# Meta-key handling in the attention value stage: zero-padded value rows, full-width probability transposes, and a rescheduled last-block meta transpose and copy-out

A Trainium2 kernel in raw Bass, reviewed for correctness before it was run.

## The reference

~~~python
import math
import jax, jax.numpy as jnp
from jax import lax
import numpy as np
D_MODEL = 1024
BATCH = 1
SEQ = 512
DEPTH = 1
N_META = 16
BLOCK = 128
ROPE_THETA = 10000.0
EPS = 1e-6
A_HEADS = 4
A_HEAD_DIM = 64
A_V_DIM = 2 * A_HEAD_DIM
A_QK_WIDTH = A_HEADS * 2 * A_HEAD_DIM
A_OUT = A_HEADS * A_V_DIM
B_HEADS = 8
B_HEAD_DIM = 64
B_OUT = B_HEADS * B_HEAD_DIM
IDX_HEADS = 8
IDX_DIM = 64
IDX_ROPE_DIM = 32
TOPK_CAP = 256
PEER_HEADS = 8
N_KEYS = 128
N_EXPERTS = N_KEYS * N_KEYS
PEER_KEY_DIM = 128
PEER_HALF = PEER_KEY_DIM // 2
PEER_TOPK = 16
SPLIT_SIZES = (
    A_QK_WIDTH, A_QK_WIDTH, A_OUT,
    B_OUT, B_HEAD_DIM, B_HEAD_DIM,
    IDX_HEADS * IDX_DIM, IDX_DIM, IDX_HEADS,
    D_MODEL, D_MODEL,
)
IN_WIDTH = int(sum(SPLIT_SIZES))
SPLIT_POINTS = tuple(int(v) for v in np.cumsum(SPLIT_SIZES)[:-1])
kernel_name = "hybrid_diffattn_dsa_peer_block"
def rms_norm(x, gain):
    xf = x.astype(jnp.float32)
    y = xf * lax.rsqrt(jnp.mean(xf * xf, axis=-1, keepdims=True) + EPS)
    return (y * gain.astype(jnp.float32)).astype(x.dtype)
def rope_tables(t_len, dim):
    inv = ROPE_THETA ** (-jnp.arange(0, dim, 2, dtype=jnp.float32) / dim)
    ang = jnp.arange(t_len, dtype=jnp.float32)[:, None] * inv[None, :]
    return jnp.cos(ang), jnp.sin(ang)
def apply_rope(x, cos, sin):
    half = x.shape[-1] // 2
    x1, x2 = x[..., :half], x[..., half:]
    c = cos[None, :, None, :].astype(x.dtype)
    s = sin[None, :, None, :].astype(x.dtype)
    return jnp.concatenate([x1 * c - x2 * s, x2 * c + x1 * s], axis=-1)
def masked_softmax(scores, mask):
    s = jnp.where(mask, scores.astype(jnp.float32), -jnp.inf)
    return jax.nn.softmax(s, axis=-1)
def diff_attention(q1, q2, k1, k2, v, lam):
    bsz, t_len, n_h, dv = v.shape
    n_blocks = t_len // BLOCK
    scale = A_HEAD_DIM ** -0.5
    key_pos = jnp.arange(t_len)
    def one_block(i):
        start = i * BLOCK
        qb1 = lax.dynamic_slice_in_dim(q1, start, BLOCK, axis=1)
        qb2 = lax.dynamic_slice_in_dim(q2, start, BLOCK, axis=1)
        causal = key_pos[None, :] <= (start + jnp.arange(BLOCK))[:, None]
        p1 = masked_softmax(jnp.einsum('bqhd,bkhd->bhqk', qb1, k1) * scale, causal)
        p2 = masked_softmax(jnp.einsum('bqhd,bkhd->bhqk', qb2, k2) * scale, causal)
        return jnp.einsum('bhqk,bkhd->bqhd', (p1 - lam * p2).astype(v.dtype), v)
    out = lax.map(one_block, jnp.arange(n_blocks))
    return out.transpose(1, 0, 2, 3, 4).reshape(bsz, t_len, n_h, dv)
def dsa_attention(q, k, v, iq, ik, iw, k_sel):
    bsz, t_len, n_h, d = q.shape
    n_blocks = t_len // BLOCK
    scale = B_HEAD_DIM ** -0.5
    key_pos = jnp.arange(t_len)
    def one_block(i):
        start = i * BLOCK
        qpos = start + jnp.arange(BLOCK)
        qb = lax.dynamic_slice_in_dim(q, start, BLOCK, axis=1)
        iqb = lax.dynamic_slice_in_dim(iq, start, BLOCK, axis=1)
        iwb = lax.dynamic_slice_in_dim(iw, start, BLOCK, axis=1)
        causal = key_pos[None, :] <= qpos[:, None]
        logits = jax.nn.relu(jnp.einsum('bqhd,bkd->bqhk', iqb, ik))
        index_score = jnp.einsum('bqh,bqhk->bqk', iwb, logits)
        index_score = jnp.where(causal[None], index_score.astype(jnp.float32), -jnp.inf)
        _, top_idx = lax.top_k(index_score, k_sel)
        valid = top_idx <= qpos[None, :, None]
        flat = top_idx.reshape(bsz, BLOCK * k_sel)[..., None]
        ks = jnp.take_along_axis(k, flat, axis=1).reshape(bsz, BLOCK, k_sel, d)
        vs = jnp.take_along_axis(v, flat, axis=1).reshape(bsz, BLOCK, k_sel, d)
        p = masked_softmax(jnp.einsum('bqhd,bqkd->bqhk', qb, ks) * scale, valid[:, :, None, :])
        return jnp.einsum('bqhk,bqkd->bqhd', p.astype(v.dtype), vs)
    out = lax.map(one_block, jnp.arange(n_blocks))
    return out.transpose(1, 0, 2, 3, 4).reshape(bsz, t_len, n_h, d)
def peer_ffn(xn, w_query, sub_keys, u, v):
    n_tok, d_model = xn.shape
    def one_block(xb):
        q = (xb @ w_query).reshape(BLOCK, PEER_HEADS, 2, PEER_HALF)
        s = jnp.einsum('thcd,hckd->thck', q, sub_keys)
        s1, i1 = lax.top_k(s[:, :, 0], PEER_TOPK)
        s2, i2 = lax.top_k(s[:, :, 1], PEER_TOPK)
        cand_s = (s1[..., :, None] + s2[..., None, :]).reshape(BLOCK, PEER_HEADS, PEER_TOPK * PEER_TOPK)
        cand_i = (i1[..., :, None] * N_KEYS + i2[..., None, :]).reshape(BLOCK, PEER_HEADS, PEER_TOPK * PEER_TOPK)
        top_s, top_c = lax.top_k(cand_s, PEER_TOPK)
        expert = jnp.take_along_axis(cand_i, top_c, axis=-1)
        g = jax.nn.softmax(top_s.astype(jnp.float32), axis=-1).astype(xb.dtype)
        ue = jnp.take(u, expert, axis=0)
        ve = jnp.take(v, expert, axis=0)
        act = jax.nn.gelu(jnp.einsum('thkd,td->thk', ue, xb), approximate=False)
        return jnp.einsum('thk,thkd->td', g * act, ve)
    out = lax.map(one_block, xn.reshape(n_tok // BLOCK, BLOCK, d_model))
    return out.reshape(n_tok, d_model)
def setup_inputs(seed: int = 0) -> dict:
    key = jax.random.key(seed)
    ks = jax.random.split(key, 24)
    f32 = jnp.float32
    def nrm(k, shape, scale):
        return jax.random.normal(k, shape, f32) * scale
    def gain(k, shape):
        return 1.0 + 0.02 * jax.random.normal(k, shape, f32)
    return {
        "x": nrm(ks[0], (BATCH, SEQ, D_MODEL), 1.0),
        "meta_tokens": nrm(ks[1], (N_META, D_MODEL), 1.0),
        "mix_norm_gain": gain(ks[2], (DEPTH, D_MODEL)),
        "w_in": nrm(ks[3], (DEPTH, D_MODEL, IN_WIDTH), D_MODEL ** -0.5),
        "a_q_norm_gain": gain(ks[4], (DEPTH, A_HEAD_DIM)),
        "a_k_norm_gain": gain(ks[5], (DEPTH, A_HEAD_DIM)),
        "a_lambda_q1": nrm(ks[6], (DEPTH, A_HEAD_DIM), 0.1),
        "a_lambda_k1": nrm(ks[7], (DEPTH, A_HEAD_DIM), 0.1),
        "a_lambda_q2": nrm(ks[8], (DEPTH, A_HEAD_DIM), 0.1),
        "a_lambda_k2": nrm(ks[9], (DEPTH, A_HEAD_DIM), 0.1),
        "a_subln_gain": gain(ks[10], (DEPTH, A_V_DIM)),
        "w_branch_a": nrm(ks[11], (DEPTH, A_OUT, D_MODEL), A_OUT ** -0.5),
        "b_q_norm_gain": gain(ks[12], (DEPTH, B_HEAD_DIM)),
        "b_k_norm_gain": gain(ks[13], (DEPTH, B_HEAD_DIM)),
        "w_branch_b": nrm(ks[14], (DEPTH, B_OUT, D_MODEL), B_OUT ** -0.5),
        "w_out": nrm(ks[15], (DEPTH, D_MODEL, D_MODEL), D_MODEL ** -0.5),
        "ffn_norm_gain": gain(ks[16], (DEPTH, D_MODEL)),
        "peer_w_query": nrm(ks[17], (DEPTH, D_MODEL, PEER_HEADS * PEER_KEY_DIM), D_MODEL ** -0.5),
        "peer_sub_keys": nrm(ks[18], (DEPTH, PEER_HEADS, 2, N_KEYS, PEER_HALF), PEER_HALF ** -0.5),
        "peer_u": nrm(ks[19], (DEPTH, N_EXPERTS, D_MODEL), D_MODEL ** -0.5),
        "peer_v": nrm(ks[20], (DEPTH, N_EXPERTS, D_MODEL), (PEER_HEADS * PEER_TOPK) ** -0.5),
    }
def reference(x, meta_tokens, mix_norm_gain, w_in, a_q_norm_gain, a_k_norm_gain,
              a_lambda_q1, a_lambda_k1, a_lambda_q2, a_lambda_k2, a_subln_gain, w_branch_a,
              b_q_norm_gain, b_k_norm_gain, w_branch_b, w_out, ffn_norm_gain,
              peer_w_query, peer_sub_keys, peer_u, peer_v):
    bsz, seq, d_model = x.shape
    t_real = N_META + seq
    t_pad = ((t_real + BLOCK - 1) // BLOCK) * BLOCK
    k_sel = min(TOPK_CAP, seq // 4)
    meta = jnp.broadcast_to(meta_tokens.astype(x.dtype)[None], (bsz, N_META, d_model))
    pad = jnp.zeros((bsz, t_pad - t_real, d_model), x.dtype)
    h = jnp.concatenate([meta, x, pad], axis=1)
    cos, sin = rope_tables(t_pad, A_HEAD_DIM)
    icos, isin = rope_tables(t_pad, IDX_ROPE_DIM)
    for layer in range(DEPTH):
        lambda_init = 0.8 - 0.6 * math.exp(-0.3 * layer)
        xn = rms_norm(h, mix_norm_gain[layer])
        proj = xn @ w_in[layer]
        aq, ak, av, bq, bk, bv, iq, ik, iw, gate_a, gate_b = jnp.split(proj, SPLIT_POINTS, axis=-1)
        aq = apply_rope(rms_norm(aq.reshape(bsz, t_pad, 2 * A_HEADS, A_HEAD_DIM), a_q_norm_gain[layer]), cos, sin)
        ak = apply_rope(rms_norm(ak.reshape(bsz, t_pad, 2 * A_HEADS, A_HEAD_DIM), a_k_norm_gain[layer]), cos, sin)
        aq = aq.reshape(bsz, t_pad, A_HEADS, 2, A_HEAD_DIM)
        ak = ak.reshape(bsz, t_pad, A_HEADS, 2, A_HEAD_DIM)
        av = av.reshape(bsz, t_pad, A_HEADS, A_V_DIM)
        lam = (jnp.exp(jnp.sum(a_lambda_q1[layer].astype(jnp.float32) * a_lambda_k1[layer].astype(jnp.float32)))
               - jnp.exp(jnp.sum(a_lambda_q2[layer].astype(jnp.float32) * a_lambda_k2[layer].astype(jnp.float32)))
               + lambda_init)
        a_out = diff_attention(aq[..., 0, :], aq[..., 1, :], ak[..., 0, :], ak[..., 1, :], av, lam)
        a_out = rms_norm(a_out, a_subln_gain[layer]) * (1.0 - lambda_init)
        y_a = a_out.reshape(bsz, t_pad, A_OUT) @ w_branch_a[layer]
        bq = apply_rope(rms_norm(bq.reshape(bsz, t_pad, B_HEADS, B_HEAD_DIM), b_q_norm_gain[layer]), cos, sin)
        bk = apply_rope(rms_norm(bk.reshape(bsz, t_pad, 1, B_HEAD_DIM), b_k_norm_gain[layer]), cos, sin)[:, :, 0]
        iq = iq.reshape(bsz, t_pad, IDX_HEADS, IDX_DIM)
        iq = jnp.concatenate([apply_rope(iq[..., :IDX_ROPE_DIM], icos, isin), iq[..., IDX_ROPE_DIM:]], axis=-1)
        ik = ik[:, :, None, :]
        ik = jnp.concatenate([apply_rope(ik[..., :IDX_ROPE_DIM], icos, isin), ik[..., IDX_ROPE_DIM:]], axis=-1)[:, :, 0]
        iw = iw * (IDX_HEADS ** -0.5 * IDX_DIM ** -0.5)
        b_out = dsa_attention(bq, bk, bv, iq, ik, iw, k_sel)
        y_b = b_out.reshape(bsz, t_pad, B_OUT) @ w_branch_b[layer]
        mixed = jax.nn.sigmoid(gate_a) * y_a + jax.nn.sigmoid(gate_b) * y_b
        h = h + mixed @ w_out[layer]
        hn = rms_norm(h, ffn_norm_gain[layer]).reshape(bsz * t_pad, d_model)
        h = h + peer_ffn(hn, peer_w_query[layer], peer_sub_keys[layer], peer_u[layer], peer_v[layer]).reshape(bsz, t_pad, d_model)
    return h[:, N_META:N_META + seq]
_drawn_inputs = setup_inputs
def setup_inputs(seed=0):
    import zlib
    import numpy as np
    out = dict(_drawn_inputs(seed))
    spreads = {}
    factors = {'mix_norm_gain': 3.172,
     'a_q_norm_gain': 6.84,
     'a_k_norm_gain': 5.882,
     'a_lambda_q1': 5.029,
     'a_lambda_k2': 8.0,
     'a_subln_gain': 5.698,
     'b_q_norm_gain': 8.0,
     'b_k_norm_gain': 8.0,
     'ffn_norm_gain': 22.271}
    for name, (base, spread) in spreads.items():
        noise = np.random.default_rng([zlib.crc32(name.encode()), seed]).standard_normal(out[name].shape)
        drawn = base * np.exp(spread * noise) if base else spread * noise
        out[name] = __import__('jax').numpy.asarray(drawn.astype(out[name].dtype))
    for name, factor in factors.items():
        out[name] = (out[name] * factor).astype(out[name].dtype)
    return out
~~~

## The kernel before

This version passed the check below.

Parts that the change does not touch are left out, as marked.

~~~python
import concourse.bass as bass
from concourse import mybir
F32 = mybir.dt.float32
F32R = mybir.dt.float32r
BF16 = mybir.dt.bfloat16
I32 = mybir.dt.int32
U32 = mybir.dt.uint32
ALU = mybir.AluOpType
ACT = mybir.ActivationFunctionType
X = mybir.AxisListType.X
P = 128
D = 1024
DC = D // P
SEQ = 512
NT = SEQ // P
META = 16
KEYS = META + SEQ
EPS = 1e-6
HEAD = 64
WIDE = 512
GROUPS = WIDE // HEAD
SMALL = 3 * HEAD + 8
A_HEADS = 4
B_HEADS = 8
IDX_HEADS = 8
IDX_ROPE = 32
TOPK = SEQ // 4
LAMBDA_INIT = 0.2
PEER_HEADS = 8
PEER_TOPK = 16
N_KEYS = 128
PEER_HALF = 64
PICKS = PEER_HEADS * PEER_TOPK
ROWS = [(a, PEER_TOPK // (a + 1)) for a in range(PEER_TOPK)]
CANDS = sum(n for _, n in ROWS)
MASKED = -1e30
UNSEEN = -1e38
TAKEN = -3e38
CHUNKS = ["ak", "small", "av", "aq", "gate", "iq", "gate", "bq", "gate", "gate"]
WITH_META = ("ak", "small", "av")
ROTATED = ("ak", "small", "aq", "iq", "bq")
STEPS = [(c, kind, i) for c, kind in enumerate(CHUNKS)
         for i in range(NT + (kind in WITH_META))]
ROT_STEPS = [n for n, (_, kind, _) in enumerate(STEPS) if kind in ROTATED]
IN_BANK = ("ak", "aq", "iq", "bq")
TAKEN_BY_ACT = [sum(kind != "iq" for _, kind, _ in STEPS[:n + 1]) for n in range(len(STEPS))]
PIECES = 2
PK = DC // PIECES
SLOTS = [(c, kind, part, i) for c, kind in enumerate(CHUNKS) for part in range(PIECES)
         for i in range(NT + (kind in WITH_META))]
EVACUATE = []
# ... lines 52 to 54 left out
TURN = []
for _n in ROT_STEPS:
    TURN.append(max([EVACUATE[_n] + 3] + [t + 1 for t in TURN[-1:]]))
LAST_SLOT = max(TURN[-1] + 2, EVACUATE[-1] + 1)
STEP_BANKS = (0, 1, 4, 5, 6, 7)
FIRST_KEYS = META + P
INDEX_GROUPS = ((0, 3), (3, 6), (6, 8))
INDEX_SLOTS = (TURN[-1] + 2, TURN[-1] + 2, TURN[-1] + 4)
ROUNDS = TOPK // 8
BASE = 16896
TOP = 228288
ROW = 4 * D
# ... lines 67 to 74 left out
def place_shared(nc, m):
# ... lines 76 to 118 left out
    m.psum = nc.alloc_psum_tensor("psum", [P, 8 * 512], F32)
# ... lines 120 to 147 left out
def project(nc, m, d):
# ... lines 149 to 185 left out
    x_loaded = [nc.alloc_semaphore(f"x_loaded{i}") for i in range(NT + 1)]
    consts = nc.alloc_semaphore("consts")
    mix_loaded = nc.alloc_semaphore("mix_loaded")
    w_loaded = [nc.alloc_semaphore(f"w_loaded{k}") for k in range(3)]
    pool_consts = nc.alloc_semaphore("pool_consts")
    keys_zeroed = nc.alloc_semaphore("keys_zeroed")
    squared = nc.alloc_semaphore("squared")
    ms_ready = nc.alloc_semaphore("ms_ready")
    root_ready = nc.alloc_semaphore("root_ready")
    lam_dots = nc.alloc_semaphore("lam_dots")
    lam_exps = nc.alloc_semaphore("lam_exps")
    xn_ready = nc.alloc_semaphore("xn_ready")
    xn_turned = nc.alloc_semaphore("xn_turned")
    gained_x = nc.alloc_semaphore("gained_x")
    x_high = nc.alloc_semaphore("x_high")
    x_low = nc.alloc_semaphore("x_low")
    w_high = nc.alloc_semaphore("w_in_high")
    w_low = nc.alloc_semaphore("w_in_low")
    multiplied = nc.alloc_semaphore("multiplied")
    evacuated = nc.alloc_semaphore("evacuated")
    head_ms = nc.alloc_semaphore("head_ms")
    head_root = nc.alloc_semaphore("head_root")
    rotated = nc.alloc_semaphore("rotated")
    turned = nc.alloc_semaphore("turned")
    turned_out = nc.alloc_semaphore("turned_out")
    first_scored = nc.alloc_semaphore("first_scored")
    first_used = nc.alloc_semaphore("first_used")
    dve_order = nc.alloc_semaphore("dve_order_a")
    pool_order = nc.alloc_semaphore("pool_order_a")
    N_CONSTS = 4 + 1 + 1 + 4 + 4
    N_PIECES = PIECES * len(CHUNKS)
# ... lines 217 to 228 left out
    with nc.Block() as block:
        @block.sync
        def _(sp):
# ... lines 232 to 245 left out
            sp.dma_start(m.subln[:], bc(d.a_subln_gain)).then_inc(consts, 16)
            for g, s in enumerate((d.a_q_norm_gain, d.a_k_norm_gain, d.b_q_norm_gain, d.b_k_norm_gain)):
                sp.dma_start(gains[:, g], bc(s)).then_inc(consts, 16)
            for g, s in enumerate((d.a_lambda_q1, d.a_lambda_q2, d.a_lambda_k1, d.a_lambda_k2)):
                sp.dma_start(lams[:, g], bc(s)).then_inc(consts, 16)
            for n in range(2, N_PIECES):
                if n >= 3:
                    sp.wait_ge(multiplied, piece_slots(n - 3))
                load_weights(n)
        @block.gpsimd
        def _(pool):
            link = chain(pool, pool_order)
            link(nc.gpsimd.memset(m.ident[:], 0.0))
            link(nc.gpsimd.memset(m.tri[:], 0.0))
            link(nc.gpsimd.affine_select(out=m.ident[:], in_=m.ident[:], compare_op=ALU.not_equal, fill=1.0,
                                         base=0, pattern=[[-1, P]], channel_multiplier=1))
            link(nc.gpsimd.affine_select(out=m.tri[:], in_=m.tri[:], compare_op=ALU.is_ge, fill=UNSEEN,
                                         base=0, pattern=[[-1, P]], channel_multiplier=1))
            nc.gpsimd.iota(iota_i[:], pattern=[[1, P]], base=0, channel_multiplier=0).then_inc(pool_consts, 1)
            nc.gpsimd.memset(m.akT[:], 0.0)
            nc.gpsimd.memset(m.bkT[:], 0.0)
            nc.gpsimd.memset(m.ikT[:], 0.0).then_inc(keys_zeroed, 1)
            for n in range(N_PIECES):
                w = width_of(n)
                pool.wait_ge(w_high, n + 1)
                nc.gpsimd.tensor_tensor(wlo[:, n % 3, :, 0:w], wraw[:, n % 3, :, 0:w], whi[n % 2][:, :, 0:w].bitcast(F32),
                                        ALU.subtract).then_inc(w_low, 1)
        @block.vector
        def _(dve):
            step = chain(dve, dve_order)
            step(nc.vector.memset(sums[:], 1.0))
            dve.wait_ge(pool_consts, 1)
            nc.vector.tensor_copy(m.ident_b[:], m.ident[:])
            nc.vector.tensor_scalar(m.tri_b[:], m.tri[:], MASKED / UNSEEN, None, ALU.mult)
            nc.vector.tensor_copy(m.iota[:], iota_i[:])
# ... lines 281 to 335 left out
                nc.vector.tensor_tensor(a, x[:, :, 0:2 * half], bcast(c, 1, heads), ALU.mult)
                nc.vector.tensor_tensor(b[:, :, 0:half], x[:, :, half:2 * half], bcast(s[:, 0:half], 1, heads), ALU.mult)
                step(nc.vector.tensor_tensor(b[:, :, half:], x[:, :, 0:half], bcast(s[:, half:], 1, heads), ALU.mult))
                return nc.vector.tensor_tensor(out, a, b, ALU.add)
            def head_scale(sq, heads, k):
                r = sq.shape[0]
                step(nc.vector.tensor_reduce(ms[0:r, 0:heads], sq, X, ALU.add))
                nc.vector.tensor_scalar(ms[0:r, 0:heads], ms[0:r, 0:heads], 1.0 / HEAD, EPS,
                                        ALU.mult, ALU.add).then_inc(head_ms, 1)
                dve.wait_ge(head_root, k)
                inverse_root(nc, step, inv[0:r, 0:heads], root[0:r, 0:heads], ms[0:r, 0:heads])
            roots = 0
            for q, n in enumerate(ROT_STEPS):
                _, kind, i = STEPS[n]
                r = rows_of(i)
                if kind == "iq":
                    dve.wait_ge(multiplied, step_slots(n))
                else:
                    dve.wait_ge(evacuated, TAKEN_BY_ACT[n])
                if q >= 1:
                    dve.wait_ge(rotated, q)
                if q >= 2:
                    dve.wait_ge(turned, q - 1)
                x = raw[0:r, q % 2]
                out = rot[0:r, q % 2]
                if kind == "small":
                    bk = x[:, 0:HEAD].rearrange("p (h w) -> p h w", h=1)
                    ik = x[:, 2 * HEAD:3 * HEAD].rearrange("p (h w) -> p h w", h=1)
                    o = out[:, 0:4 * HEAD].rearrange("p (h w) -> p h w", h=4)
                    roots += 1
                    sq = part[0:r, 0, 0:HEAD].rearrange("p (h w) -> p h w", h=1)
                    step(nc.vector.tensor_tensor(sq, bk, bk, ALU.mult))
                    head_scale(sq, 1, roots)
                    cg, sg = gained["bk"]
                    step(rotate(o[:, 0:1], bk, cg[0:r, i], sg[0:r, i], HEAD // 2))
                    step(nc.vector.tensor_scalar(o[:, 0], o[:, 0], inv[0:r, 0:1], None, ALU.mult))
                    step(rotate(o[:, 2:3, 0:IDX_ROPE], ik, icos[0:r, i], isin[0:r, i], IDX_ROPE // 2))
                    step(nc.vector.tensor_copy(o[:, 2, IDX_ROPE:], ik[:, 0, IDX_ROPE:]))
                    nc.vector.tensor_copy(m.bv[0:r, i], x[:, HEAD:2 * HEAD])
                    if i < NT:
                        nc.vector.tensor_scalar(m.iw[:, i], x[:, 3 * HEAD:SMALL], IDX_HEADS ** -0.5 * HEAD ** -0.5,
                                                None, ALU.mult)
                    nc.vector.tensor_copy(o[:, 1], o[:, 0])
# ... lines 379 to 390 left out
                step(nc.vector.tensor_tensor(xh, xh, bcast(inv[0:r, 0:GROUPS], 2, HEAD), ALU.mult))
                rotate_in_bank(oh, xh, cg[0:r, i], sg[0:r, i], HEAD // 2).then_inc(rotated, 1)
            for h in range(IDX_HEADS):
                dve.wait_ge(first_used, 1 + sum(hi <= h for _, hi in INDEX_GROUPS))
# ... lines 395 to 407 left out
        def _(act):
# ... lines 409 to 420 left out
            def split_weights(n):
# ... lines 422 to 424 left out
                w = width_of(n)
                nc.scalar.copy(whi[n % 2][:, :, 0:w], wraw[:, n % 3, :, 0:w]).then_inc(w_high, 1)
            split_weights(0)
            for i in range(NT + 1):
                lo = columns_of(i)
                act.wait_ge(gained_x, i + 1)
                nc.scalar.copy(xTh[:, :, lo:lo + rows_of(i)], scratch_of(i)).then_inc(x_high, 1)
            act.wait_ge(xn_turned, NT + 1)
            split_weights(1)
            act.wait_ge(lam_dots, 1)
            nc.scalar.activation(lam2[:], lam2[:], ACT.Exp).then_inc(lam_exps, 1)
            act.wait_ge(keys_zeroed, 1)
            def turn_out(q):
                _, kind, i = STEPS[ROT_STEPS[q]]
# ... lines 439 to 452 left out
                else:
                    dst = m.iqT[:, :, i * P:i * P + r] if kind == "iq" else m.abqT[:, i, int(kind == "bq")]
                    nc.scalar.copy(dst, ps).then_inc(turned_out, 1)
            def evacuate(n):
                c, kind, i = STEPS[n]
# ... lines 458 to 462 left out
                if kind in ROTATED:
# ... lines 464 to 468 left out
                    if kind == "small":
                        nc.scalar.copy(raw[0:r, q % 2, 0:SMALL], ps[:, 0:SMALL]).then_inc(evacuated, 1)
                    else:
                        nc.scalar.activation(raw[0:r, q % 2], ps, ACT.Square).then_inc(evacuated, 1)
# ... lines 473 to 476 left out
                elif kind == "av":
                    nc.scalar.copy(m.av[0:r, i], ps).then_inc(evacuated, 1)
                else:
                    g = CHUNKS[:c].count("gate")
                    nc.scalar.activation(m.gates[:, i, g * WIDE:(g + 1) * WIDE], ps, ACT.Sigmoid).then_inc(evacuated, 1)
            for slot in range(LAST_SLOT):
# ... lines 483 to 493 left out
                for k, (lo, hi) in enumerate(INDEX_GROUPS):
                    if INDEX_SLOTS[k] + 1 == slot:
                        act.wait_ge(first_scored, k + 1)
                        if k == 0:
                            act.wait_ge(rotated, len(ROT_STEPS))
                        nc.scalar.activation(first_relu[:, lo:hi].rearrange("p h k -> p (h k)"),
                                             bank(m, 2 + k % 2)[:, 0:(hi - lo) * FIRST_KEYS], ACT.Relu
                                             ).then_inc(first_used, 1)
        @block.tensor
        def _(pe):
# ... lines 504 to 524 left out
            for slot in range(LAST_SLOT):
                if slot < NT:
                    turn_x(slot + 1)
                if slot < len(SLOTS):
# ... lines 529 to 543 left out
                    for k in range(PK):
                        xh, xl = (t[:, part * PK + k, lo:lo + P] for t in (xTh, xTl))
                        wh = whi[piece % 2][:, k, 0:w]
                        wl = wlo[:, piece % 3, k, 0:w]
                        nc.tensor.matmul(ps, xh, wh, start=(part == 0 and k == 0), stop=False)
                        nc.tensor.matmul(ps, xh, wl, start=False, stop=False)
                        last = nc.tensor.matmul(ps, xl, wh, start=False, stop=(part == PIECES - 1 and k == PK - 1))
                    last.then_inc(multiplied, 1)
                for q in range(len(TURN)):
                    if TURN[q] == slot:
                        turn(q)
                for k, (lo, hi) in enumerate(INDEX_GROUPS):
                    if INDEX_SLOTS[k] == slot:
                        pe.wait_ge(turned_out, len(ROT_STEPS))
                        if k == 2:
                            pe.wait_ge(first_used, 1)
                        for h in range(lo, hi):
                            last = nc.tensor.matmul(bank(m, 2 + k % 2)[:, (h - lo) * FIRST_KEYS:(h - lo + 1) * FIRST_KEYS],
                                                    m.iqT[:, h // 2, 0:P], m.ikT[:, h % 2, 0:FIRST_KEYS],
                                                    start=True, stop=True, skip_group_check=True)
                        last.then_inc(first_scored, 1)
UNITS = A_HEADS + B_HEADS
ALL_UNITS = [(i, kind, h) for i in range(NT)
             for kind, heads in (("a", A_HEADS), ("b", B_HEADS)) for h in range(heads)]
IDX_PER_UNIT = IDX_HEADS // A_HEADS
def keys_of(i):
    return META + (i + 1) * P
def blocks_of(i):
    return [(META + b * P, P, b, b * P) for b in range(i + 1)] + [(0, META, NT, NT * P)]
def scores_of_unit(i, kind, h):
    return [(i, kind, h, s) for s in range(2 if kind == "a" else 1)]
def scores_beside(i, kind, h):
    heads = range(IDX_PER_UNIT * h, IDX_PER_UNIT * (h + 1)) if kind == "a" and i + 1 < NT else ()
    return [(i + 1, "idx", head, 0) for head in heads]
PLAN = [s for u in ALL_UNITS for s in scores_of_unit(*u) + scores_beside(*u)]
SCORE = {key: n for n, key in enumerate(PLAN)}
def score_banks():
    out, users, at = [], {}, 0
    for n, (i, _, _, _) in enumerate(PLAN):
        wide = 1 + (keys_of(i) > 512)
        at += at % wide
        mine = [(at + b) % 4 for b in range(wide)]
        out.append((mine[0], max(users.get(b, -1) for b in mine)))
        users.update({b: n for b in mine})
        at += wide
    return out
SCORE_BANKS = score_banks()
TURN_BANK, VALUE_BANK, SIDE = 4, 5, 6
def probs_slot(kind, h, s):
    return 2 * (h % 2) + s if kind == "a" else h % 4
def probs_users():
    out, users = {}, {}
    for u, (i, kind, h) in enumerate(ALL_UNITS):
        for s in range(2 if kind == "a" else 1):
            slot = probs_slot(kind, h, s)
# ... lines 599 to 601 left out
PROBS_USERS = probs_users()
def softmaxes_before(i, kind, h, s=0):
    return i * (2 * A_HEADS + B_HEADS) + (2 * h + s if kind == "a" else 2 * A_HEADS + h)
TURN_OUTS, BRANCH_B, BRANCH_A, TURN_MIXED, OUT_LEFT, OUT_RIGHT = 3, 4, 5, 6, 7, 8
SQUARES, ROOTS, TURN_HN, QUERY_LEFT, QUERY_RIGHT, TURN_Q = 9, 10, 11, 12, 13, 14
LAST_STEP = NT * UNITS + TURN_Q
FIRST_COLUMN = NT * UNITS + TURN_OUTS
W_PIECES = 12
W_SLOTS = 4
GATHERED = NT - 1
DENSE = NT - 1
WIDTH = DENSE * P
ROUTE = [0, 1, GATHERED, 2]
SCORE_FIRST, SCORE_FIRST_REST, SCORE_SECOND = 33, 34, NT * UNITS + 2
FIND_AT = ((40, 41, 42, 43, 44), (52, 53, 54, 55, 56))
PAIR_AT = (45, 57)
BEST_AT = (46, 58)
PICK_AT = ((48, 49, 50, 51), (59, 60, 61, 62))
SETTLE_AT = (52, 63)
HOT = 4
TURN_TOKENS = 8 * HOT
TURNS = P // TURN_TOKENS
TURN_GROUPS = TURN_TOKENS // HOT
TURN_PAIRS = 2 * TURNS
HIT_HEADS = 2
STORED = DENSE - 1
STORES = 8
TAIL_COLUMNS = LAST_STEP - FIRST_COLUMN + 1
AHEAD = (0, 15, 9, 9)
STARTS = [0]
for _i in range(1, NT):
    STARTS.append(STARTS[-1] + AHEAD[_i] + TURN_PAIRS)
STARTS = [None] + STARTS[:DENSE]
TURNS_AT = [None] + [STARTS[i] + AHEAD[i] for i in range(1, NT)]
TAIL_AT = TURNS_AT[DENSE] + TURN_PAIRS
PAIRS = N_KEYS // 2
FIRST_PAIR = TAIL_COLUMNS // 2
assert TAIL_COLUMNS % 2 == 0 and FIRST_PAIR + 7 < TURNS_AT[1]
assert TAIL_AT < PAIRS and AHEAD[2] > STORES and AHEAD[3] > STORES
U_COLS = 4
UH_COLS = 3
U_RING = 6
CHOSEN_DOTS = 8
GAP_DOTS = 28
FIRST_GATHERS = 2 * TURNS_AT[1] + 1
# ... lines 647 to 658 left out
DOTS = dot_plan()
DOTS_AT = {}
for _k, (_kind, _i, _g, _) in enumerate(DOTS):
    DOTS_AT.setdefault((_kind, _i, _g if _kind == "turn" else 0), []).append(_k)
GATHER_AT = [FIRST_GATHERS] * U_RING + [min(DOTS[k][3] + 2, N_KEYS) for k in range(PICKS - U_RING)]
def mix_and_route(nc, m, d):
# ... lines 665 to 726 left out
    hn0 = bank(m, 0, 2)
    names = ("scored scores_used max_ready idx_added bias_ready combined p_turned pT_main meta_turned pT_ready valued a_read b_read "
             "sub_ms_ready sub_root_ready outs_ready outs_turned outT_ready pieced branch_read mixed_ready mixed_turned "
             "mixedT_ready streamed squared ms_ready root_ready hn_ready hn_turned hnT_ready x_split q_out q_turned qT_ready "
             "keys_loaded gain_loaded routed s_out s_read shifted exped picks_ready picks_turned "
             "hot_rows hot_ready hot_used gate_out stage_stored u_high u_low hidden activated "
             "gathers_known dotted act0_ready dve_order").split()
    s = {n: nc.alloc_semaphore("m_" + n) for n in names}
    w_loaded = [nc.alloc_semaphore(f"piece_loaded{k}") for k in range(W_SLOTS)]
    u_loaded = [nc.alloc_semaphore(f"u_loaded{k}") for k in range(U_COLS)]
    act_stored = [nc.alloc_semaphore(f"act_stored{k}") for k in range(2)]
    gathered = [nc.alloc_semaphore(f"gathered{k}") for k in range(U_RING)]
    late = experts(nc, m, d, s, act_stored)
    def unit(i, kind, h):
        return i * UNITS + (h if kind == "a" else A_HEADS + h)
    def score_bank(n):
        i = PLAN[n][0]
        return bank(m, SCORE_BANKS[n][0], 1 + (keys_of(i) > 512))[:, 0:keys_of(i)]
    def turned_meta(i):
        at = (i + 1) % NT * P
        return bank(m, TURN_BANK)[0:META, at:at + P]
    def phase_of(step, t):
        return step - UNITS * (t + 1)
    def pieces_in(step):
        out = []
        for t in range(NT):
            j = phase_of(step, t)
            first = {BRANCH_B: 0, BRANCH_A: 2, OUT_LEFT: 4, OUT_RIGHT: 6, QUERY_LEFT: 8, QUERY_RIGHT: 10}.get(j)
            if first is not None:
                out += [W_PIECES * t + first, W_PIECES * t + first + 1]
        return out
    with nc.Block() as block:
        @block.sync
# ... lines 760 to 812 left out
        def _(pe):
            pe.sem_inc(s["hot_used"], 2)
            def score_of(i, kind, h, side):
# ... lines 816 to 820 left out
                if kind == "idx":
                    q, k = m.iqT[:, h // 2, i * P:(i + 1) * P], m.ikT[:, h % 2]
                elif kind == "a":
                    q, k = m.abqT[:, i, 0, h], m.akT[:, side, h]
                else:
# ... lines 826 to 828 left out
                for c in range(0, w, 512):
                    e = min(w, c + 512)
                    plain = kind == "idx"
                    last = nc.tensor.matmul(ps[:, c:e], q, k[:, c:e], start=True, stop=plain, skip_group_check=True)
                    if kind == "b":
                        last = nc.tensor.matmul(ps[:, c:e], m.ident_b[:], bias[:, i % 2, c:e], start=False, stop=True,
                                                skip_group_check=True)
                if kind == "a":
                    for c in range(0, w, 512):
                        f, e = max(c, w - P), min(w, c + 512)
                        if f < e:
                            last = nc.tensor.matmul(ps[:, f:e], m.ident_b[:], m.tri_b[:, f - (w - P):e - (w - P)],
                                                    start=False, stop=True, skip_group_check=True)
                last.then_inc(s["scored"], 1)
            def turn(i, kind, h):
                u = unit(i, kind, h)
                if kind == "a":
                    pe.wait_ge(s["combined"], i * A_HEADS + h + 1)
                    p = probs[:, 2 * (h % 2)]
                else:
                    pe.wait_ge(s["scores_used"], SCORE[(i, "b", h, 0)] + 1)
                    p = probs[:, h % 4]
                if u >= 1:
                    pe.wait_ge(s["pT_ready"], u)
                for key, n, t, col in blocks_of(i)[0:i + 1 + (i < NT - 1)]:
                    dst = turned_meta(i) if t == NT else bank(m, TURN_BANK)[0:n, col:col + P]
                    last = nc.tensor.transpose(dst, p[:, key:key + n], m.ident[:])
                last.then_inc(s["p_turned"], 1)
            def turn_last_meta(kind, h):
                pe.wait_ge(s["pT_main"], unit(0, kind, h) + 1)
                p = probs[:, 2 * (h % 2) if kind == "a" else h % 4]
                nc.tensor.transpose(turned_meta(NT - 1), p[:, 0:META], m.ident[:]).then_inc(s["meta_turned"], 1)
            def value(i, kind, h):
                u = unit(i, kind, h)
                pe.wait_ge(s["pT_ready"], u + 1)
                if h == 0 and kind == "b":
                    pe.wait_ge(s["a_read"], i + 1)
                elif h == 0 and i >= 1:
                    pe.wait_ge(s["b_read"], i)
                blocks = blocks_of(i)
                for k, (_, n, t, col) in enumerate(blocks):
                    if kind == "a":
                        dst, v = bank(m, VALUE_BANK)[:, h * P:(h + 1) * P], m.av[0:n, t, h * P:(h + 1) * P]
                    else:
                        dst, v = bank(m, VALUE_BANK)[:, h * HEAD:(h + 1) * HEAD], m.bv[0:n, t]
                    last = nc.tensor.matmul(dst, pT[0:n, u % 2, col:col + P], v,
                                            start=(k == 0), stop=(k == len(blocks) - 1), skip_group_check=True)
                last.then_inc(s["valued"], 1)
            def piece(p):
                pe.wait_ge(w_loaded[p % W_SLOTS], 16 * (p // W_SLOTS + 1))
                return w_ring[p % W_SLOTS]
            def turn_outs(t):
                if t >= 1:
                    pe.wait_ge(s["qT_ready"], t)
                for k, src in enumerate((out_b, out_a)):
                    if k == 0:
                        pe.wait_ge(s["b_read"], t + 1)
                    else:
                        pe.wait_ge(s["outs_ready"], t + 1)
                    for c in range(4):
                        last = nc.tensor.transpose(bank(m, SIDE + k)[:, c * P:(c + 1) * P],
                                                   src[:, t % 2, c * P:(c + 1) * P], m.ident[:])
                    last.then_inc(s["outs_turned"], 1)
            def branch(t, k):
                for half in range(2):
# ... lines 894 to 898 left out
                    for c in range(4):
                        last = nc.tensor.matmul(bank(m, SIDE + half), headT[:, 4 * k + c], w[:, c],
                                                start=(c == 0), stop=(c == 3))
                    last.then_inc(s["pieced"], 1)
# ... lines 903 to 949 left out
            def column(n, lo=0, hi=DC):
                if lo == 0:
                    if n == 0:
                        pe.wait_ge(s["x_split"], DENSE)
                        pe.wait_ge(s["pT_ready"], len(ALL_UNITS))
                    if n == 1:
                        pe.wait_ge(s["b_read"], NT)
# ... lines 957 to 970 left out
            def turn_picks(i):
                pe.wait_ge(s["picks_ready"], i)
                for k in range(3):
                    last = nc.tensor.transpose(bank(m, 2)[:, k * P:(k + 1) * P], picks[:, (i - 1) % 2, k], m.ident[:])
                last.then_inc(s["picks_turned"], 1)
            def gates(i):
                for g in range(TURNS * TURN_GROUPS):
# ... lines 978 to 982 left out
                    for q in range(HOT):
                        last_mm = nc.tensor.matmul(bank(m, 6 + b)[:, q * P:(q + 1) * P], hot[:, b, 0, q],
                                                   hot[:, b, 1, q], start=True, stop=True, skip_group_check=True)
                    last_mm.then_inc(s["hot_used"], 1)
            for step in range(LAST_STEP + 1):
                if step < len(ALL_UNITS):
                    for key in scores_of_unit(*ALL_UNITS[step]):
                        score_of(*key)
                if 2 <= step < len(ALL_UNITS) + 2:
                    turn(*ALL_UNITS[step - 2])
                if 3 <= step < len(ALL_UNITS) + 3:
                    value(*ALL_UNITS[step - 3])
                if (NT - 1) * UNITS + 2 <= step < NT * UNITS + 2:
                    turn_last_meta(*ALL_UNITS[step - 2][1:])
                if step < len(ALL_UNITS):
                    for key in scores_beside(*ALL_UNITS[step]):
                        score_of(*key)
                beside(step)
                if step == SCORE_FIRST:
                    pe.wait_ge(s["keys_loaded"], 16)
                    pe.wait_ge(s["streamed"], 4)
                    route(0, 0, SIDE)
                if step == SCORE_FIRST_REST:
                    pe.wait_ge(s["s_out"], 1)
                    route(0, 1, SIDE)
                if step == SCORE_SECOND:
                    pe.wait_ge(s["scores_used"], len(PLAN))
                    pe.wait_ge(s["pT_ready"], len(ALL_UNITS))
                    route(1, 0, 0)
                    route(1, 1, 2)
                if step >= FIRST_COLUMN:
# ... lines 1014 to 1026 left out
                turn_picks(i)
                gates(i)
            alone(TAIL_AT, PAIRS)
            late.multiply(pe)
        @block.scalar
        def _(act):
            act.sem_inc(s["gate_out"], 2)
            def turn_out(i, kind, h):
                u = unit(i, kind, h)
                act.wait_ge(s["p_turned"], u + 1)
                if u >= 2:
                    act.wait_ge(s["valued"], u - 1)
                main = nc.scalar.copy(pT[:, u % 2, 0:(i + 1) * P], bank(m, TURN_BANK)[:, 0:(i + 1) * P])
                if i == NT - 1:
                    main.then_inc(s["pT_main"], 1)
                    act.wait_ge(s["meta_turned"], unit(0, kind, h) + 1)
                nc.scalar.copy(pT[0:META, u % 2, NT * P:], turned_meta(i)).then_inc(s["pT_ready"], 1)
            def use_score(i, kind, h, side):
                n = SCORE[(i, kind, h, side)]
                w = keys_of(i)
                if kind == "idx":
                    act.wait_ge(s["scored"], n + 1)
                    if (i - 1) * IDX_HEADS + h >= 4:
                        act.wait_ge(s["idx_added"], (i - 1) * IDX_HEADS + h - 3)
                    nc.scalar.activation(relu_ring[:, h % 4, 0:w], score_bank(n), ACT.Relu).then_inc(s["scores_used"], 1)
                    return
                j = softmaxes_before(i, kind, h, side)
                act.wait_ge(s["max_ready"], j + 1)
                before = PROBS_USERS[(i, kind, h, side)]
                if before >= (NT - 1) * UNITS:
                    act.wait_ge(s["meta_turned"], before - (NT - 1) * UNITS + 1)
                elif before >= 0:
                    act.wait_ge(s["p_turned"], before + 1)
                slot = probs_slot(kind, h, side)
# ... lines 1061 to 1063 left out
            def beside(step):
                for t in range(NT):
                    if step == UNITS * t + ROOTS:
                        act.wait_ge(s["sub_ms_ready"], t + 1)
                        nc.scalar.activation(sub_root[:], sub_ms[:], ACT.Sqrt).then_inc(s["sub_root_ready"], 1)
# ... lines 1069 to 1076 left out
                    elif j == TURN_MIXED + 1:
                        act.wait_ge(s["mixed_turned"], t + 1)
                        nc.scalar.copy(mixedT[:].rearrange("p c t -> p (c t)"), bank(m, SIDE, 2)).then_inc(s["mixedT_ready"], 1)
                    elif j == SQUARES:
                        act.wait_ge(s["streamed"], 2 * t + 2)
# ... lines 1082 to 1086 left out
                    elif j in (QUERY_LEFT + 1, QUERY_RIGHT + 1):
                        half = int(j == QUERY_RIGHT + 1)
                        act.wait_ge(s["pieced"], W_PIECES * t + 10 + 2 * half)
                        nc.scalar.copy(row[:, half * 512:(half + 1) * 512], bank(m, SIDE + half)).then_inc(s["q_out"], 1)
                    elif j == TURN_Q + 1:
                        act.wait_ge(s["q_turned"], t + 1)
                        nc.scalar.copy(m.abqT[:, t].rearrange("p a h t -> p (a h t)"), bank(m, SIDE, 2)
                                       ).then_inc(s["qT_ready"], 1)
            def score_out(r, c, b):
                act.wait_ge(s["routed"], 2 * r + c + 1)
                if r >= 1 and c == 0:
                    act.wait_ge(s["s_read"], r)
                nc.scalar.copy(s_sb[:].rearrange("p (c h) k -> p c (h k)", c=2)[:, c], bank(m, b, 2)).then_inc(s["s_out"], 1)
            def exps(r):
                act.wait_ge(s["shifted"], r + 1)
                nc.scalar.activation(top[:], top[:], ACT.Exp).then_inc(s["exped"], 1)
            def u_high(n):
                act.wait_ge(u_loaded[n % U_COLS], 16 * (n // U_COLS + 1))
                if n >= UH_COLS:
                    act.wait_ge(s["hidden"], n - UH_COLS + 1)
                nc.scalar.copy(uh[:, n % UH_COLS], u[:, n % U_COLS]).then_inc(s["u_high"], 1)
            def column(n):
                act.wait_ge(s["hidden"], n + 1)
# ... lines 1110 to 1117 left out
            def gates(i):
                if i >= 2:
                    act.wait_ge(s["stage_stored"], 16 * (i - 1) * STORES)
                for g in range(TURNS * TURN_GROUPS):
                    b = g % 2
                    if b == 1:
                        column(2 * TURNS_AT[i] + g // 2)
                    act.wait_ge(s["hot_used"], (i - 1) * TURNS * TURN_GROUPS + g + 3)
                    nc.scalar.copy(stage[:, :, g * HOT:(g + 1) * HOT].rearrange("p j t -> p t j"),
                                   bank(m, 6 + b).rearrange("p (t j) -> p t j", t=HOT)).then_inc(s["gate_out"], 1)
            for step in range(LAST_STEP + 2):
                early = (NT - 1) * UNITS + 2 <= step < len(ALL_UNITS) + 2
                if early:
                    turn_out(*ALL_UNITS[step - 2])
                if step < len(ALL_UNITS):
                    for key in scores_of_unit(*ALL_UNITS[step]):
                        use_score(*key)
                beside(step)
                if 2 <= step and not early and step < len(ALL_UNITS) + 2:
                    turn_out(*ALL_UNITS[step - 2])
                if step < len(ALL_UNITS):
                    for key in scores_beside(*ALL_UNITS[step]):
                        use_score(*key)
                if step == SCORE_FIRST + 1:
                    score_out(0, 0, SIDE)
                if step == SCORE_FIRST_REST + 1:
                    score_out(0, 1, SIDE)
                if step == BEST_AT[0] + 1:
                    exps(0)
                if step == len(ALL_UNITS) + 1:
                    for n in range(UH_COLS):
                        u_high(n)
# ... lines 1150 to 1202 left out
        def _(dve):
# ... lines 1204 to 1243 left out
            def read_a(i):
                dve.wait_ge(s["valued"], unit(i, "a", A_HEADS - 1) + 1)
                if i >= 2:
                    dve.wait_ge(s["outs_turned"], 2 * (i - 1))
# ... lines 1248 to 1250 left out
            def read_b(i):
                dve.wait_ge(s["scores_used"], SCORE[(i, "b", B_HEADS - 1, 0)] + 1)
                link(nc.vector.reciprocal(recip[:, A_HEADS:], total[:, 2 * A_HEADS:]))
                dve.wait_ge(s["valued"], unit(i, "b", B_HEADS - 1) + 1)
                nc.vector.tensor_tensor(out_b[:, i % 2].rearrange("p (h w) -> p h w", h=B_HEADS),
                                        bank(m, VALUE_BANK).rearrange("p (h w) -> p h w", h=B_HEADS),
                                        bcast(recip[:, A_HEADS:], 2, HEAD), ALU.mult).then_inc(s["b_read"], 1)
            def sub_squares(t):
                a = out_a[:, t % 2]
# ... lines 1260 to 1475 left out
RING = 8
HIGH_RING = 4
V_RING = 8
LOADS = 16 * (2 + STORED)
class Experts:
    pass
def experts(nc, m, d, s, act_stored):
# ... lines 1483 to 1509 left out
    loaded = [nc.alloc_semaphore(f"pair_loaded{k}") for k in range(RING // 2)]
    gathered = [nc.alloc_semaphore(f"v_gathered{k}") for k in range(V_RING)]
    names = "v_high v_low gate_kept gated w_high w_low summed mixed added stored".split()
    s = s | {n: nc.alloc_semaphore(n) for n in names}
# ... lines 1514 to 1589 left out
    def high_of_v(act, n):
        if n == 0:
            act.wait_ge(s["picks_turned"], DENSE)
        if n % 2 == 0:
            act.wait_ge(loaded[n // 2], LOADS)
        nc.scalar.copy(gate[n // 2][:, n % 2, kept], m.stage[:, n, :]).then_inc(s["gate_kept"], 1)
        nc.scalar.copy(vh[n], v[n // 2][:, n % 2]).then_inc(s["v_high"], 1)
    def high_parts(act):
        act.wait_ge(s["hidden"], N_KEYS)
        def body(r, first, last):
            for k in range(RING):
# ... lines 1601 to 1603 left out
                if not first or k >= 2:
                    if k % 2 == 0:
                        act.wait_ge(loaded[k // 2], r * LOADS + LOADS)
                    nc.scalar.copy(gate[k // 2][:, k % 2, kept], m.stage[:, bass.ds(n, 1), :].rearrange("p o t -> p (o t)")
                                   ).then_inc(s["gate_kept"], 1)
                    nc.scalar.copy(vh[k % HIGH_RING], v[k // 2][:, k % 2]).then_inc(s["v_high"], 1)
                act.wait_ge(s["gated"], n + 1)
                nc.scalar.copy(wh[k % HIGH_RING][:], gate[k // 2][:, k % 2]).then_inc(s["w_high"], 1)
        rounds(act, body)
    def low_parts(dve, n):
# ... lines 1614 to 1682 left out
def kernel(**inputs):
# ... lines 1684 to 1723 left out
    args = {n: nc.dram_tensor("in_" + n, v.shape, mybir.dt.from_np(v.dtype), kind="ExternalInput").ap()
            for n, v in arrays.items()}
    args["out"] = nc.dram_tensor("out", (SEQ, D), F32, kind="ExternalOutput").ap()
    args["gate_mat"] = nc.dram_tensor("gate_mat", (STORED, N_KEYS, N_KEYS, P), F32, kind="Internal").ap()
    args["act_mat"] = nc.dram_tensor("act_mat", (N_KEYS, N_KEYS, WIDTH), F32, kind="Internal").ap()
# ... lines 1729 to 1732 left out
~~~

## The change

The 16 meta keys become a full 128-row block. Row block `NT` of `m.av` and `m.bv` is zeroed, so extra probability columns multiply zeros and every transpose, copy and value matmul spans 128 partitions. For the first three query blocks the meta transpose sits beside the others, and one ACT copy evacuates the bank. For the last block, whose four key blocks fill the bank, the meta transpose and its copy-out move behind the side work on PE and ACT, so that neither engine waits at once for the other.

~~~diff
--- before.py
+++ after.py
@@ -263,8 +263,10 @@
                                          base=0, pattern=[[-1, P]], channel_multiplier=1))
             nc.gpsimd.iota(iota_i[:], pattern=[[1, P]], base=0, channel_multiplier=0).then_inc(pool_consts, 1)
             nc.gpsimd.memset(m.akT[:], 0.0)
             nc.gpsimd.memset(m.bkT[:], 0.0)
+            nc.gpsimd.memset(m.av[:, NT], 0.0)
+            nc.gpsimd.memset(m.bv[:, NT], 0.0)
             nc.gpsimd.memset(m.ikT[:], 0.0).then_inc(keys_zeroed, 1)
             for n in range(N_PIECES):
                 w = width_of(n)
                 pool.wait_ge(w_high, n + 1)
@@ -344,8 +346,9 @@
                                         ALU.mult, ALU.add).then_inc(head_ms, 1)
                 dve.wait_ge(head_root, k)
                 inverse_root(nc, step, inv[0:r, 0:heads], root[0:r, 0:heads], ms[0:r, 0:heads])
             roots = 0
+            dve.wait_ge(keys_zeroed, 1)
             for q, n in enumerate(ROT_STEPS):
                 _, kind, i = STEPS[n]
                 r = rows_of(i)
                 if kind == "iq":
@@ -568,9 +571,9 @@
 IDX_PER_UNIT = IDX_HEADS // A_HEADS
 def keys_of(i):
     return META + (i + 1) * P
 def blocks_of(i):
-    return [(META + b * P, P, b, b * P) for b in range(i + 1)] + [(0, META, NT, NT * P)]
+    return [(META + b * P, b, b * P) for b in range(i + 1)] + [(0, NT, (i + 1) * P)]
 def scores_of_unit(i, kind, h):
     return [(i, kind, h, s) for s in range(2 if kind == "a" else 1)]
 def scores_beside(i, kind, h):
     heads = range(IDX_PER_UNIT * h, IDX_PER_UNIT * (h + 1)) if kind == "a" and i + 1 < NT else ()
@@ -741,11 +744,8 @@
         return i * UNITS + (h if kind == "a" else A_HEADS + h)
     def score_bank(n):
         i = PLAN[n][0]
         return bank(m, SCORE_BANKS[n][0], 1 + (keys_of(i) > 512))[:, 0:keys_of(i)]
-    def turned_meta(i):
-        at = (i + 1) % NT * P
-        return bank(m, TURN_BANK)[0:META, at:at + P]
     def phase_of(step, t):
         return step - UNITS * (t + 1)
     def pieces_in(step):
         out = []
@@ -849,30 +849,29 @@
                     pe.wait_ge(s["scores_used"], SCORE[(i, "b", h, 0)] + 1)
                     p = probs[:, h % 4]
                 if u >= 1:
                     pe.wait_ge(s["pT_ready"], u)
-                for key, n, t, col in blocks_of(i)[0:i + 1 + (i < NT - 1)]:
-                    dst = turned_meta(i) if t == NT else bank(m, TURN_BANK)[0:n, col:col + P]
-                    last = nc.tensor.transpose(dst, p[:, key:key + n], m.ident[:])
+                for key, _, col in blocks_of(i)[0:NT]:
+                    last = nc.tensor.transpose(bank(m, TURN_BANK)[:, col:col + P], p[:, key:key + P], m.ident[:])
                 last.then_inc(s["p_turned"], 1)
             def turn_last_meta(kind, h):
                 pe.wait_ge(s["pT_main"], unit(0, kind, h) + 1)
                 p = probs[:, 2 * (h % 2) if kind == "a" else h % 4]
-                nc.tensor.transpose(turned_meta(NT - 1), p[:, 0:META], m.ident[:]).then_inc(s["meta_turned"], 1)
+                nc.tensor.transpose(bank(m, TURN_BANK)[:, 0:P], p[:, 0:P], m.ident[:]).then_inc(s["meta_turned"], 1)
             def value(i, kind, h):
                 u = unit(i, kind, h)
                 pe.wait_ge(s["pT_ready"], u + 1)
                 if h == 0 and kind == "b":
                     pe.wait_ge(s["a_read"], i + 1)
                 elif h == 0 and i >= 1:
                     pe.wait_ge(s["b_read"], i)
                 blocks = blocks_of(i)
-                for k, (_, n, t, col) in enumerate(blocks):
+                for k, (_, t, col) in enumerate(blocks):
                     if kind == "a":
-                        dst, v = bank(m, VALUE_BANK)[:, h * P:(h + 1) * P], m.av[0:n, t, h * P:(h + 1) * P]
+                        dst, v = bank(m, VALUE_BANK)[:, h * P:(h + 1) * P], m.av[:, t, h * P:(h + 1) * P]
                     else:
-                        dst, v = bank(m, VALUE_BANK)[:, h * HEAD:(h + 1) * HEAD], m.bv[0:n, t]
-                    last = nc.tensor.matmul(dst, pT[0:n, u % 2, col:col + P], v,
+                        dst, v = bank(m, VALUE_BANK)[:, h * HEAD:(h + 1) * HEAD], m.bv[:, t]
+                    last = nc.tensor.matmul(dst, pT[:, u % 2, col:col + P], v,
                                             start=(k == 0), stop=(k == len(blocks) - 1), skip_group_check=True)
                 last.then_inc(s["valued"], 1)
             def piece(p):
                 pe.wait_ge(w_loaded[p % W_SLOTS], 16 * (p // W_SLOTS + 1))
@@ -991,14 +990,14 @@
                 if 2 <= step < len(ALL_UNITS) + 2:
                     turn(*ALL_UNITS[step - 2])
                 if 3 <= step < len(ALL_UNITS) + 3:
                     value(*ALL_UNITS[step - 3])
-                if (NT - 1) * UNITS + 2 <= step < NT * UNITS + 2:
-                    turn_last_meta(*ALL_UNITS[step - 2][1:])
                 if step < len(ALL_UNITS):
                     for key in scores_beside(*ALL_UNITS[step]):
                         score_of(*key)
                 beside(step)
+                if (NT - 1) * UNITS + 2 <= step < NT * UNITS + 2:
+                    turn_last_meta(*ALL_UNITS[step - 2][1:])
                 if step == SCORE_FIRST:
                     pe.wait_ge(s["keys_loaded"], 16)
                     pe.wait_ge(s["streamed"], 4)
                     route(0, 0, SIDE)
@@ -1035,13 +1034,15 @@
                 u = unit(i, kind, h)
                 act.wait_ge(s["p_turned"], u + 1)
                 if u >= 2:
                     act.wait_ge(s["valued"], u - 1)
-                main = nc.scalar.copy(pT[:, u % 2, 0:(i + 1) * P], bank(m, TURN_BANK)[:, 0:(i + 1) * P])
-                if i == NT - 1:
-                    main.then_inc(s["pT_main"], 1)
-                    act.wait_ge(s["meta_turned"], unit(0, kind, h) + 1)
-                nc.scalar.copy(pT[0:META, u % 2, NT * P:], turned_meta(i)).then_inc(s["pT_ready"], 1)
+                if i < NT - 1:
+                    nc.scalar.copy(pT[:, u % 2, 0:(i + 2) * P], bank(m, TURN_BANK)[:, 0:(i + 2) * P]).then_inc(s["pT_ready"], 1)
+                else:
+                    nc.scalar.copy(pT[:, u % 2, 0:NT * P], bank(m, TURN_BANK)).then_inc(s["pT_main"], 1)
+            def last_meta_out(kind, h):
+                act.wait_ge(s["meta_turned"], unit(0, kind, h) + 1)
+                nc.scalar.copy(pT[:, unit(NT - 1, kind, h) % 2, NT * P:], bank(m, TURN_BANK)[:, 0:P]).then_inc(s["pT_ready"], 1)
             def use_score(i, kind, h, side):
                 n = SCORE[(i, kind, h, side)]
                 w = keys_of(i)
                 if kind == "idx":
@@ -1132,9 +1133,11 @@
                 if step < len(ALL_UNITS):
                     for key in scores_of_unit(*ALL_UNITS[step]):
                         use_score(*key)
                 beside(step)
-                if 2 <= step and not early and step < len(ALL_UNITS) + 2:
+                if early:
+                    last_meta_out(*ALL_UNITS[step - 2][1:])
+                elif 2 <= step < len(ALL_UNITS) + 2:
                     turn_out(*ALL_UNITS[step - 2])
                 if step < len(ALL_UNITS):
                     for key in scores_beside(*ALL_UNITS[step]):
                         use_score(*key)
~~~

## The check

The check is the build for the chip, then a run in the instruction-level simulator with its race detector on. The run must end, and the outputs must be finite and agree with the reference within bounds. The ways it can end:

A. it passes
B. a data race: two accesses to the same memory (SBUF, PSUM or DRAM) that nothing orders, a PSUM bank conflict among them
C. a semaphore race: a wait that different increments can meet, or an increment or clear that is not ordered with a wait and can change what the wait sees
D. deadlock or hang: instructions wait on each other for ever, whether the build finds the cycle, the simulator stops, or the run times out
E. NaN or inf turns up in an output or on the way
F. wrong values: finite, but they differ from the reference by more than the check allows
G. a read of memory that was never written or still holds another tile's data, or an access out of bounds
H. the build refuses the kernel: no space, an operand or instruction that the hardware rules do not allow, or a check of the builder such as low-precision accumulation
I. the chip stops the program with an error

## The review, before the run

**Order of PE and ACT in the last query block (least trusted).** Block 3 is units 36 to 47, so `early` covers steps 38 to 49.

- PE now runs in each step: scores, `turn(step-2)`, `value(step-3)`, `beside(step)`, then `turn_last_meta(step-2)`.
- ACT runs: `turn_out(step-2)`, `use_score(step)`, `beside(step)`, `last_meta_out(step-2)`.

`use_score` guards the probs slot with `act.wait_ge(s["meta_turned"], before - (NT - 1) * UNITS + 1)`. For head kind "a" the slot is `2 * (h % 2) + s`, so unit 38 (a2) reuses the slots of unit 36, and unit 39 (a3) those of unit 37. Unit 40 (b0) reuses slot 0 of unit 38. In these three steps ACT needs the meta transpose of unit step-2, which PE issues in the same step, now after `beside(step)`.

The question is whether PE's `beside` in those steps needs ACT's `beside` of the same step.

- **Step 38:** `phase_of(38, 1)` = 38 - 24 = 14 = `TURN_Q`. PE must transpose the query row there. Its right half is copied by ACT at `QUERY_RIGHT + 1` = 14, in ACT's `beside(38)`, signalled by `q_out`. PE's TURN_Q body is not shown, but it cannot read that row without this copy. ACT reaches `beside(38)` only after `use_score(3,"a",2,0)`, which waits for `meta_turned` >= 1. The first `meta_turned` increment comes after PE's `beside(38)`. This is a cycle.
- **Step 39:** the same cycle appears in lines that are shown. `phase_of(39, 2)` = 3 = `TURN_OUTS`, and `turn_outs(2)` does `pe.wait_ge(s["qT_ready"], t)` with t = 2. The second `qT_ready` increment is ACT's `j == TURN_Q + 1` for t = 1, in ACT's `beside(39)`. ACT stands before it in `use_score` for unit 39, waiting for `meta_turned` >= 2, which PE gives only after `beside(39)`.

In the old order `turn_last_meta` preceded `beside` on PE. It needed only `pT_main` from ACT's `turn_out`, the first thing ACT does in the step, so no cycle existed. From b1 on, the slot's earlier user is three or four units back and the wait is already met. Steps 38 to 40 are the exposed ones, and step 38 is reached first.

**Semaphore counts.** `pT_ready` still rises once per unit: in `turn_out` for blocks 0 to 2 and in `last_meta_out` for block 3. `pT_main` and `meta_turned` rise 12 times each. The totals agree; only the order fails.

**TURN_BANK.** `turn` waits for `pT_ready` >= u. The meta overwrite of columns 0:P waits for `pT_main`, so the bank is never overwritten under ACT's read.

**pT.** `act.wait_ge(s["valued"], u - 1)` protects the half being reused. For i <= 2 the copy covers (i+2)*P columns, matching `blocks_of(i)`. For i = 3 the main copy gives 4P and the meta copy the fifth block.

**Indices.** `blocks_of(i)[0:NT]` has i+2 entries for i <= 2 and drops only the meta block for i = 3. `p[:, 0:P]` is inside `keys_of(i)` >= 144, so the widened read is of written data.

**Zeroed rows.** The `av` and `bv` memsets precede the `ikT` memset that raises `keys_zeroed`, the same cover `akT` and `bkT` already use. ACT waits for it before evacuating and DVE now waits before its `bv` copies. Pool does not depend on DVE before that increment, so the new DVE wait is safe.

**Numerics.** Extra probability rows are finite and meet zeros, so sums are unchanged.

**Build.** The memsets have the same form as existing ones. The dtype of `av` is not shown, which leaves a small doubt.

Chances: A 3%, B 2%, C 1%, D 90%, E 1%, F 1%, G 1%, H 1%, I 0%.

Forecast: D

## The result

The version deadlocked.

~~~text
DeadlockException: Deadlock detected!
simulate(): machine quiescent with 61 timeline(s) still parked — deadlock:
  core 0 I-10835: parked on SemWait { wait: SyncWait { sync_type: semaphore, id: 183, ant_name: Some("m_u_high"), wait_mode: sem_ge_imm, wait_value: Some(1), wait_reg: None }, receive_overhead_ns: 35 }
  core 0 I-10837: parked on DeviceAcquire { device: Engine { engine: Pool, component: WAIT_STAGE }, role: OTHER, parts: DeviceParts { mask: 65535, mode: 0 } }
  core 0 I-10839: parked on DeviceAcquire { device: Engine { engine: Pool, component: WAIT_STAGE }, role: OTHER, parts: DeviceParts { mask: 65535, mode: 0 } }
  core 0 I-10841: parked on DeviceAcquire { device: Engine { engine: Pool, component: WAIT_STAGE }, role: OTHER, parts: DeviceParts { mask: 65535, mode: 0 } }
  core 0 I-10843: parked on DeviceAcquire { device: Engine { engine: Pool, component: WAIT_STAGE }, role: OTHER, parts: DeviceParts { mask: 65535, mode: 0 } }
  core 0 I-10845: parked on DeviceAcquire { device: Engine { engine: Pool, component: WAIT_STAGE }, role: OTHER, parts: DeviceParts { mask: 65535, mode: 0 } }
  core 0 I-10847: parked on DeviceAcquire { device: Engine { engine: Pool, component: WAIT_STAGE }, role: OTHER, parts: DeviceParts { mask: 65535, mode: 0 } }
  core 0 I-10849: parked on DeviceAcquire { device: Engine { engine: Pool, component: WAIT_STAGE }, role: OTHER, parts: DeviceParts { mask: 65535, mode: 0 } }
  core 0 I-10851: parked on DeviceAcquire { device: Engine { engine: Pool, component: WAIT_STAGE }, role: OTHER, parts: DeviceParts { mask: 65535, mode: 0 } }
  core 0 I-10859: parked on DeviceAcquire { device: Engine { engine: Pool, component: ISSUE_QUEUE }, role: OTHER, parts: DeviceParts { mask: 65535, mode: 0 } }
  core 0 I-12744: parked on SemWait { wait: SyncWait { sync_type: semaphore, id: 136, ant_name: Some("m_scores_used"), wait_mode: sem_ge_imm, wait_value: Some(78), wait_reg: None }, receive_overhead_ns: 7 }
  core 0 I-12745: parked on DeviceAcquire { device: Engine { engine: DVE, component: WAIT_STAGE }, role: OTHER, parts: DeviceParts { mask: 65535, mode: 0 } }
  core 0 I-12747: parked on DeviceAcquire { device: Engine { engine: DVE, component: WAIT_STAGE }, role: OTHER, parts: DeviceParts { mask: 65535, mode: 0 } }
  core 0 I-12749: parked on DeviceAcquire { device: Engine { engine: DVE, component: WAIT_STAGE }, role: OTHER, parts: DeviceParts { mask: 65535, mode: 0 } }
  core 0 I-12751: parked on DeviceAcquire { device: Engine { engine: DVE, component: WAIT_STAGE
~~~

## The repair

A later version passed the same check. Against the failing version:

~~~diff
--- before.py
+++ after.py
@@ -1124,22 +1124,25 @@
                     if b == 1:
                         column(2 * TURNS_AT[i] + g // 2)
                     act.wait_ge(s["hot_used"], (i - 1) * TURNS * TURN_GROUPS + g + 3)
                     nc.scalar.copy(stage[:, :, g * HOT:(g + 1) * HOT].rearrange("p j t -> p t j"),
                                    bank(m, 6 + b).rearrange("p (t j) -> p t j", t=HOT)).then_inc(s["gate_out"], 1)
             for step in range(LAST_STEP + 2):
                 early = (NT - 1) * UNITS + 2 <= step < len(ALL_UNITS) + 2
                 if early:
                     turn_out(*ALL_UNITS[step - 2])
+                if early:
+                    beside(step)
                 if step < len(ALL_UNITS):
                     for key in scores_of_unit(*ALL_UNITS[step]):
                         use_score(*key)
-                beside(step)
+                if not early:
+                    beside(step)
                 if early:
                     last_meta_out(*ALL_UNITS[step - 2][1:])
                 elif 2 <= step < len(ALL_UNITS) + 2:
                     turn_out(*ALL_UNITS[step - 2])
                 if step < len(ALL_UNITS):
                     for key in scores_beside(*ALL_UNITS[step]):
                         use_score(*key)
                 if step == SCORE_FIRST + 1:
                     score_out(0, 0, SIDE)
~~~

## Which parts matter

Each of these was run through the same check:

- only the part of the repair at lines 1133 to 1133 (from `if step < len(ALL_UNITS):`) of the failing version: failed with a data race ("PsumBankConflict: PSUM bank conflict (core 0): DVE READ(psum) and the earlier Activation READ(psum) both use PSUM bank 6, partitions 0-31, and nothing orders them: the earlier instruction is Activation instruction #284 and engine DVE is only synchronized with Activation instructions through #282. Two engines may not access one 2048-byte PSUM bank within the same 32-partition quadrant at the same time, reads included and whether or not their bytes overlap (here partitions 0-127 on Activation and 0-127 on DVE): the bank is one single-ported RAM per partiti")
- only the part of the repair at lines 1136 to 1136 (from `beside(step)`) of the failing version: deadlocked, as before

## Why

**The lines.** On PE the change moves `turn_last_meta(*ALL_UNITS[step - 2][1:])` from before `beside(step)` to after it. ACT keeps `use_score(*key)` ahead of its own `beside(step)`. Either order is harmless alone; together they close a cycle.

**Code order at step 38.** The step concerns units 38 (block 3, a2) and 36 (a0).

- PE runs the scores of unit 38, `turn` of 36, `value` of 35, `beside(38)`, then `turn_last_meta` of 36. That last call holds the first `meta_turned` increment.
- ACT runs `turn_out` of 36, `use_score` of unit 38, then `beside(38)`, then `last_meta_out` of 36.

**Who waits for whom.** `probs_slot` gives a2 the slots 0 and 1, last used by unit 36. ACT therefore meets `act.wait_ge(s["meta_turned"], before - (NT - 1) * UNITS + 1)` with 36 - 36 + 1 = 1. PE raises that only after its `beside(38)`.

`phase_of(38, 1)` is 38 - 24 = 14, which is both `TURN_Q` and `QUERY_RIGHT + 1`. PE's query transpose needs the right half of the query row. ACT copies that half and raises `q_out` in its `beside(38)`, which stands behind the wait on `meta_turned`. Neither engine can move.

**The message.** `PLAN` has 24 entries in each of blocks 0 to 2, so block 3 starts at entry 72 and a2 holds entries 76 and 77. DVE is parked on `m_scores_used` at 78. ACT raises that semaphore in `PLAN` order, so ACT never finished entry 77. A stop at step 39 would have left 78 already reached. Pool's wait for `m_u_high` at 1 follows from this, because ACT first calls `u_high` at step 49.

**The repair.** In early steps ACT now runs `turn_out`, `beside(step)`, `use_score`, `last_meta_out`. `q_out` rises before ACT waits for `meta_turned`, so PE passes `beside(38)` and issues the meta transpose. Step 39 is freed the same way: `turn_outs(2)` waits for `qT_ready` at 2, which ACT now raises before its wait for `meta_turned` at 2. This removes the cycle; it does not silence the check.

**The parts.** The repair is one move written as two edits, and the runs show that both are needed.

- The added early `beside(step)` alone leaves the old call in place, so early steps run it twice. That run failed with a PSUM bank conflict on bank 6 instead of a deadlock. A second pass repeats reads of the side banks and over-counts their semaphores.
- The `if not early` guard alone removes ACT's `beside` from the early steps. `q_out` then never rises at step 38, and the run deadlocked.

The zeroing of `m.av` and `m.bv`, the DVE wait on `keys_zeroed`, the full-width transposes and the new `blocks_of` have nothing to do with the hang; the repair leaves them as they are. Putting PE's meta transpose back before `beside(step)` should also break the cycle; not run.

**Not settled.** The printed message ends before any PE or ACT entry, and PE's `TURN_Q` body is left out, so its wait on `q_out` is inferred. Which line of the DVE program holds the wait for 78 is not shown, nor which repeated ACT read met DVE in the part run.

## On a chip

The fault would hang a chip too, since each engine would wait on a semaphore that the other raises only later in its own program. "Debugging Trainium Hangs" in the Trainium skill lists an unsatisfiable set of semaphore waits as a cause of hangs, and the execute would end at its timeout. This rests on that page and the code; no chip run is shown.

## The review in hindsight

The review was right, in both letter and place. The deciding step was to write out each engine's order in one early step and ask whether PE's `beside` needs ACT's `beside` of the same step. It then worked out `phase_of(38, 1)` as 14 and the `meta_turned` wait as 1, and said that step 38 is reached first. The DVE wait at 78 agrees with that.

One small overstatement: it says the step 39 cycle appears in "lines that are shown". `turn_outs` and the `qT_ready` increment are shown, but the part of PE's `beside` that calls `turn_outs` at that phase is left out. For step 38 it did say that the `TURN_Q` body is not shown and that the dependence is inferred.

## What to carry to other kernels

When a step that raises a semaphore is moved past a block of other work on one engine, list every wait inside that block and find where the other engine raises it. If the increment needed lies behind a wait for that same run of the moved step, the two engines are locked, even though every count still agrees. Check the steps where a buffer slot is reused soonest, because there the wait may fall in the same trip as its increment. When work is moved within a loop, remove the old call together with adding the new one: here each half alone failed.
